# A change to a kernel

A Trainium2 kernel in raw Bass. Each change is traced through the code before it is run; then its result is given, and at the end why.

## The inputs

From the reference program:

~~~python
D_MODEL = 1024
BATCH = 1
SEQ = 512
DEPTH = 2
HEAD_DIM = 64
FOX_HEADS = 6
DIFF_HEADS = 4
DIFF_QK_DIM = 32
DIFF_V_DIM = 64
DSA_HEADS = 6
DSA_KV_DIM = 64
IDX_HEADS = 4
IDX_DIM = 64
DSA_TOPK = 256
ROPE_THETA = 500000.0
ROPE_FRACTION = 4
Q_BLOCK = 128
NORM_EPS = 1e-6
FFN_HIDDEN = -(-8 * D_MODEL // (3 * 256)) * 256
MIX_WIDTH = FOX_HEADS * HEAD_DIM + DIFF_HEADS * DIFF_V_DIM + DSA_HEADS * HEAD_DIM
SPLIT_SIZES = (
    FOX_HEADS * HEAD_DIM,
    FOX_HEADS * HEAD_DIM,
    FOX_HEADS * HEAD_DIM,
    FOX_HEADS,
    DIFF_HEADS * 2 * DIFF_QK_DIM,
    DIFF_HEADS * 2 * DIFF_QK_DIM,
    DIFF_HEADS * DIFF_V_DIM,
    DSA_HEADS * HEAD_DIM,
    DSA_KV_DIM,
    DSA_KV_DIM,
    IDX_HEADS * IDX_DIM,
    IDX_DIM,
    IDX_HEADS,
)
IN_WIDTH = sum(SPLIT_SIZES)
DEPTH_2 = 1
CHUNK = 64
LEFT_CHUNKS = 8
BAND = LEFT_CHUNKS + 1
ATTN_HEADS = 8
D_ATTN = ATTN_HEADS * HEAD_DIM
MAX_REL = 256
REL_FUTURE = CHUNK - 1
N_REL = REL_FUTURE + MAX_REL + 1
N_BRANCH = 2
def setup_inputs(seed=0):
    out = dict(first_inputs(seed))
    for name, value in second_inputs(seed + 1).items():
        if name != "x":
            out[name + "_2"] = value
    return out
def setup_inputs(seed=0):
    import zlib
    import numpy as np
    out = dict(_drawn_inputs(seed))
    spreads = {}
    factors = {'fox_qn': 5.565,
     'fox_kn': 5.888,
     'diff_qn': 3.655,
     'diff_kn': 3.068,
     'diff_subln': 3.412,
     'dsa_qn': 8.0,
     'dsa_kn': 5.714,
     'mix_norm_gain_2': 3.372,
     'b_gate_2': 5.967,
     'q_gain_2': 8.0,
     'k_gain_2': 8.0,
     'rel_bias_2': 3.531,
     'ssm_lambda_re_2': 64.0,
     'ssm_lambda_im_2': 3.157,
     'ssm_b_re_2': 3.153,
     'ssm_b_im_2': 3.804,
     'ssm_c_re_2': 3.437,
     'ssm_c_im_2': 3.564,
     'b_glu_2': 26.963,
     'group_bias_2': 35.522,
     'expert_bias_2': 36.451,
     'ffn_norm_gain_2': 5.537}
    for name, (base, spread) in spreads.items():
        noise = np.random.default_rng([zlib.crc32(name.encode()), seed]).standard_normal(out[name].shape)
        drawn = base * np.exp(spread * noise) if base else spread * noise
        out[name] = __import__('jax').numpy.asarray(drawn.astype(out[name].dtype))
    for name, factor in factors.items():
        out[name] = (out[name] * factor).astype(out[name].dtype)
    return out
~~~

## The kernel

This version passes the check below. Parts that the changes do not touch are left out, as marked.

~~~python
import math
from contextlib import ExitStack
import concourse.bass as bass
from concourse import mybir
F32 = mybir.dt.float32
F32R = mybir.dt.float32r
ALU = mybir.AluOpType
ACT = mybir.ActivationFunctionType
AX = mybir.AxisListType.X
P = 128
SEQ = 512
TB = SEQ // P
D = 1024
KD = D // P
DEPTH = 2
# ... lines 16 to 19 left out
HEAD = 64
FOX = 6
DIFF = 4
# ... lines 23 to 39 left out
ST = GROUPS * STATE // P
# ... lines 41 to 44 left out
ROUTES = MOE_G + EXPERTS
CHOSEN = 2
# ... lines 47 to 50 left out
C_ID, C_TRI, C_ONE, C_CHUNK, C_CAUSAL = 0, P, 2 * P, 3 * P, 4 * P
C_ROPE = C_CAUSAL + SEQ
# ... lines 53 to 66 left out
        self.nc, self.ctx = nc, ctx
    def sb(self, name, shape, dt=F32, ctx=None, side=None):
        return (ctx or self.ctx).enter_context(self.nc.sbuf_tensor(name + self.tag, shape, dt, side=side))
    def psum(self, name, shape, ctx):
        return ctx.enter_context(self.nc.psum_tensor(name + self.tag, shape, F32))
    def sem(self, name, ctx):
        s = ctx.enter_context(self.nc.semaphore(name + self.tag))
        self.to_clear.append(s)
        return s
# ... lines 76 to 86 left out
    def link(ins):
        count[0] += 1
        ins.then_inc(sem, 1)
        engine.wait_ge(sem, count[0])
# ... lines 91 to 97 left out
def pairs(engine, n, step, peel_last=False):
# ... lines 99 to 107 left out
def transpose_split(core, name, src, hi, lo, tiles, gain=None, gain_dram=None, norm=False, ahead=None, rows=None):
    nc = core.nc
    with ExitStack() as st:
# ... lines 111 to 125 left out
        turned = core.sem(f"{name}_turned", st)
        hi_done = core.sem(f"{name}_hi_done", st)
        lo_done = core.sem(f"{name}_lo_done", st)
        ident = core.const[:, C_ID:C_ID + P]
        with nc.Block() as block:
# ... lines 131 to 149 left out
            def _(act):
                if norm:
                    for t in range(0, TB, 2):
                        nc.scalar.activation(scratch[t][:], src[:, t, :], ACT.Square,
                                             accum_out=ss[:, t:t + 1]).then_inc(squared, 1)
                if gain is not None:
                    act.wait_ge(gain_in, 16)
                for k in range(tiles):
# ... lines 158 to 160 left out
                    else:
                        nc.scalar.activation(hi[:, k, :], banks[k % 4][:], ACT.Copy,
                                             scale=gain[:, k:k + 1]).then_inc(hi_done, 1)
            @block.vector
            def _(dve):
                if norm:
                    for t in range(1, TB, 2):
                        nc.vector.tensor_tensor_reduce(out=scratch[t][:], in0=src[:, t, :], in1=src[:, t, :], scale=1.0,
                                                       scalar=0.0, op0=ALU.mult, op1=ALU.add,
                                                       accum_out=ss[:, t:t + 1]).then_inc(squared_dve, 1)
# ... lines 171 to 191 left out
            def _(pe):
                def turn(k, t):
                    last = nc.tensor.transpose(banks[k % 4][:, t * P:(t + 1) * P], xs[:, t, k * P:(k + 1) * P], ident)
                    if t == TB - 1:
                        last.then_inc(turned, 1)
# ... lines 197 to 206 left out
class FirstChunks:
    def __init__(self, core, name, chunk_dram, ctx):
        self.core, self.dram = core, chunk_dram
# ... lines 210 to 214 left out
    def split_hi(self, act):
        act.wait_ge(self.loaded[0], 16)
        self.core.nc.scalar.copy(self.core.w_hi[0][:], self.core.raw[0][:]).then_inc(self.hi_done, 1)
# ... lines 218 to 221 left out
class NextNorm:
    def __init__(self, core, name, slots, gain_row, banks, ctx):
        self.core, self.slots, self.gain_row, self.banks = core, slots, gain_row, banks
        self.gain_in, self.squared, self.rooted, self.scaled, self.turned, self.hi_done, self.lo_done = (
            core.sem(f"{name}_{n}", ctx) for n in ("gain_in", "squared", "rooted", "scaled", "turned", "hi_done", "lo_done"))
# ... lines 227 to 229 left out
        bank = self.banks[2 * (t % 2) + h][:].rearrange("p (k n) -> p k n", n=P)
        cut = (slice(None), slice(4 * h, 4 * h + 4), slice(t * P, (t + 1) * P))
        return bank, self.core.h_hi[cut], self.core.h_lo[cut]
    def square(self, act, t):
        if t >= 2:
            act.wait_ge(self.turned, 2 * (t - 1))
        self.core.nc.scalar.activation(self.slots[t % 2], self.core.x[:, t, :], ACT.Square,
                                       accum_out=self.core.norm_ss[:, t:t + 1]).then_inc(self.squared, 1)
    def root(self, pool, t):
        s_t = self.core.norm_ss[:, t:t + 1]
        pool.wait_ge(self.squared, t + 1)
        self.core.nc.gpsimd.tensor_scalar(s_t, s_t, 1.0 / D, NORM_EPS, ALU.mult, ALU.add).then_inc(self.rooted, 1)
# ... lines 242 to 244 left out
    def scale(self, dve, t):
# ... lines 246 to 250 left out
    def turn(self, pe, t):
# ... lines 252 to 254 left out
        for h in range(2):
# ... lines 256 to 259 left out
            last.then_inc(self.turned, 1)
    def hi(self, act, t):
        for h in range(2):
            bank, hi, _ = self.half(t, h)
            act.wait_ge(self.turned, 2 * t + h + 1)
            self.core.nc.scalar.copy(hi, bank).then_inc(self.hi_done, 1)
# ... lines 266 to 270 left out
class RouteNorm(NextNorm):
# ... lines 272 to 283 left out
    def out(self, act, t):
        for h in range(2):
            act.wait_ge(self.turned, 2 * t + h + 1)
# ... lines 287 to 289 left out
            self.core.nc.scalar.copy(self.turned_rows[t % 2][:, 4 * h:4 * h + 4, :], bank).then_inc(self.lo_done, 1)
# ... lines 291 to 298 left out
    def biased(self, dve):
        dve.wait_ge(self.summed, TB)
        bias = bcast(self.core.par2[:, G_BIAS:G_BIAS + ROUTES].unsqueeze(1), [P, TB, ROUTES])
        self.core.nc.vector.tensor_tensor(self.core.logit[:], self.logit_ps[:, 0:TB * ROUTES].rearrange("p (t r) -> p t r", t=TB),
                                          bias, ALU.add)
def feed_forward(core, name, groups, w_gate, w_up, w_down, next_chunk, next_gain):
# ... lines 305 to 307 left out
    with ExitStack() as st:
# ... lines 309 to 334 left out
        with nc.Block() as block:
# ... lines 336 to 364 left out
            def _(act):
                def hidden(g, s):
# ... lines 367 to 371 left out
                    for b in range(HB):
                        act.wait_ge(prod_done, HB * g + b + 1)
                        nc.scalar.copy(hid_hi[s][:, b, :], act_t[:, b, :]).then_inc(hid_hi_done, 1)
                def split(g, s, m, sem):
# ... lines 376 to 383 left out
                    nc.scalar.copy(hi_w, raw).then_inc(hi_done, 1)
# ... lines 385 to 501 left out
HEADS = FOX + 2 * DIFF + DSA
STEPS = HEADS * TB
DIF0, DSA0 = FOX, FOX + 2 * DIFF
UNIT_SLOT = tuple(u % 4 for u in range(12)) + (4, 5, 0, 1, 2, 3, 0, 1)
UNITS = 2 * FOX + 4 + 4
TOP_EARLY = 3
NORMED = (1, 2, 3, 4, 6, 7, 9, 10)
DENSE = {}
for _n, _x in enumerate((c, t, part) for c in range(5, MIX_IN) for t in range(TB) for part in range(len(PARTS))):
    DENSE.setdefault(_n // 3 if _n < 36 else 12 + (_n - 36) * 11 // 12, []).append(_x)
UNIT_AT = {4: 4, 5: 5, 8: 6, 9: 7, 12: 8, 13: 9, 16: 10, 17: 11, 18: 12, 20: 13, 26: 14, 28: 15, 44: 16, 45: 17, 51: 18, 56: 19}
# ... lines 513 to 515 left out
SEARCH_AT = {_n: _j for _j, _n in enumerate(_m for _m in range(44) if _m % TB < 2 or _m in (22, 26, 30, 34))}
LAST = STEPS + 4
TURN_AT = {45: 0, 46: 1, 48: 2, 55: 3, 65: 4, 68: 5, 77: 6, LAST: 7}
OUT_AT = {}
# ... lines 520 to 525 stand in the diff
    if a < DSA0:
        g, m = divmod(a - DIF0, 4)
        return 2 * FOX + 2 * g, 2 * FOX + 2 * g + 1, DIFF_D * m, DIFF_D * (m + 1)
    p, m = divmod(a - DSA0, 2)
    return (16, 17, 19)[p], 18, HEAD * m, HEAD * (m + 1)
def stack_step(e):
    a = DIF0 + e
    turned = max(n for n, u in UNIT_AT.items() if u in (head_units(a) if a < DSA0 else head_units(a)[:1]))
    return max(turned + 1, TB * (a - 1) if e >= 2 else 0)
def stack_parts(e):
    return 8 if e < 2 * DIFF else 2
def mixer(core, w, layer):
# ... lines 538 to 544 left out
    with ExitStack() as st:
# ... lines 546 to 549 left out
        o_flat = core.sb("mix_out", [P, TB * D], ctx=st)
# ... lines 551 to 559 left out
        z, e, lf = (core.sb(f"forget_{n}", [P, TB, FOX], ctx=st) for n in "zel")
        work = core.sb("topk_work", [P, sum((i + 1) * P for i in BLK)], ctx=st)
        best = core.sb("topk_best", [P, TB, 8], ctx=st)
        prob = [core.sb(f"prob{i}", [P, (i + 1) * P], ctx=st) for i in range(TB)]
# ... lines 564 to 571 stand in the diff
        sub_gain = core.sb("subln_gain", [P, HEAD], ctx=st)
        sub = [core.sb(f"subln_ss{m}", [P, TB * 2], ctx=st) for m in range(2)]
        s_ps = [core.psum(f"s_ps{b}", [P, SEQ], st) for b in range(3)]
        t_ps = [core.psum(f"t_ps{b}", [P, SEQ], st) for b in range(2)]
# ... lines 576 to 581 stand in the diff
        relu = prob_t
        od = dqk[:].rearrange("p t (m d) -> p t m d", d=HEAD)
        o_hi, o_lo = h_hi, h_lo
        offs = {i: sum((b + 1) * P for b in range(1, i)) for i in BLK}
        top = {i: work[:, offs[i]:offs[i] + (i + 1) * P] for i in BLK}
        ident = const[:, C_ID:C_ID + P]
        rope = const[:, C_ROPE:C_ROPE + TB * ROPE_COLS].rearrange("p (t c) -> p t c", t=TB)
        spent = fqk[:].rearrange("p t h d -> p (t h d)")[:, D:D + 4 * SEQ].bitcast(F32R).rearrange("p (s n) -> p s n", n=SEQ)
        u_hi, u_lo = ([v_[:] for v_ in u_m] + [spent[:, 2 * m + s, :] for s in range(2)] for m, u_m in enumerate((u_hi, u_lo)))
        def sem(name):
            return core.sem(f"mix_{name}", st)
        par_in, w_loaded = sem("par_in"), [sem("w_in0"), sem("w_in1")]
        norm = NextNorm(core, "n2", [sqk[:].rearrange("p t d -> p (t d)")[:, n * D:(n + 1) * D] for n in range(2)],
                        fqk[:].rearrange("p t h d -> p (t h d)")[:, 0:D], [s_ps[0], s_ps[1], s_ps[2], t_ps[0]], st)
# ... lines 596 to 600 left out
        masked, found, taken = sem("masked"), sem("found"), sem("taken")
        zed, logged, lf_done, c_sum, c_done, ones = (sem(n) for n in ("zed", "logged", "lf_done", "c_sum", "c_done", "ones"))
# ... lines 603 to 610 stand in the diff
        order = [("dense", n) for n in range(3 * TB)] + [("idx", n) for n in range(3)]
        order += [("dense", n) for n in range(3 * TB, 5 * TB - 1)] + [("unit", 0), ("unit", 1), ("dense", 5 * TB - 1), ("unit", 2), ("unit", 3)]
# ... lines 613 to 617 left out
        place = {key: n for n, key in enumerate(order)}
# ... lines 619 to 621 left out
            return {"dense": evicted, "idx": idx_out, "unit": unit_out, "ot": ot_lo, "out": added}[kind], i + 1
        def chunk_used(c):
# ... lines 624 to 631 stand in the diff
                a, b = ((0, 2), (2, FOX), (FOX, FOX + 4), (FOX + 4, 2 * FOX))[c - 1]
                return fqk[:, :, a:b, 0:HEAD], b - a, HEAD
# ... lines 634 to 637 left out
        def stacks_in(e):
            return stacked[e % 2], 16 * sum(stack_parts(d) for d in range(e % 2, e + 1, 2))
        def unit_rows(u):
            return FOXW if u < 2 * FOX else P
        with nc.Block() as block:
            @block.sync
            def _(sp):
                sp.dma_start(par[:], w["params"][layer].partition_broadcast(P)).then_inc(par_in, 16)
                sp.dma_start(core.lam_init[:], w["lam"][layer].partition_broadcast(P)).then_inc(par_in, 16)
# ... lines 647 to 651 left out
                def copy_rows(e, dst, half, src, rows):
                    to = slice(half * (rows.stop - rows.start), (half + 1) * (rows.stop - rows.start))
                    sp.dma_start(dst[to, :].bitcast(F32), src[rows, :].bitcast(F32)).then_inc(stacked[e % 2], 16)
                def stack_rows(e):
                    qu, ku, r0, r1 = head_units(DIF0 + e)
                    q, k = UNIT_SLOT[qu], UNIT_SLOT[ku]
                    sp.wait_ge(unit_lo, max(qu, ku) + 1 if e < 2 * DIFF else qu + 1)
                    if e >= 2:
                        sp.wait_ge(scored, TB * (DIF0 + e - 1))
# ... lines 661 to 669 left out
                for n in range(LAST + 1):
                    if UNIT_AT.get(n - 1) == 2 * FOX - 1:
                        sp.wait_ge(unit_turned, 2 * FOX)
# ... lines 673 to 684 left out
            def _(pool):
# ... lines 686 to 699 left out
                def unit(u):
                    r, s = unit_rows(u), UNIT_SLOT[u]
                    pool.wait_ge(unit_out, u + 1)
                    if s in UNIT_SLOT[:u]:
# ... lines 704 to 707 left out
                        else:
                            pool.wait_ge(*stacks_in(user - DIF0 - 1))
                            pool.wait_ge(*stacks_in(user - DIF0))
# ... lines 711 to 715 left out
                nc.gpsimd.memset(fqk[:, :, 0:FOX, HEAD + 1:HEAD + 2], 1.0).then_inc(ones, 1)
                nc.gpsimd.memset(fqk[:, :, FOX:2 * FOX, HEAD:HEAD + 1], 1.0).then_inc(ones, 1)
# ... lines 718 to 730 left out
                for n in range(LAST + 1):
# ... lines 732 to 736 left out
                    if n - 1 in MIX_AT:
                        m = MIX_AT.index(n - 1)
                        pool.wait_ge(sub_meaned, m + 1)
                        nc.gpsimd.tensor_tensor(sub[m][:], sub[m][:], half[:, 0:2 * TB], ALU.pow).then_inc(sub_rooted, 1)
# ... lines 741 to 746 left out
            def _(act):
                def split_hi(c, h):
# ... lines 749 to 754 left out
                    nc.scalar.copy(w_hi[s][:, cols], w_raw[s][:, cols]).then_inc(hi_done, 1)
# ... lines 756 to 791 left out
                def unit_out_of(u):
# ... lines 793 to 800 left out
                    nc.scalar.activation(unit_in[u % 2][0:r, :], bank("unit", u)[0:r, :], ACT.Copy,
                                         scale=core.gain_t[0:r, col:col + 1]).then_inc(unit_out, 1)
                def relu_of(i):
                    for h in range(IDX):
# ... lines 805 to 808 left out
                        nc.scalar.activation(relu[m % 2][:, 0:(i + 1) * P], s_ps[m % 3][:, 0:(i + 1) * P], ACT.Relu,
                                             scale=HEAD ** -0.5).then_inc(relued, 1)
# ... lines 811 to 827 stand in the diff
                    for t in range(TB):
                        evict(c, t)
                        if c == 0 and t == 0:
                            act.wait_ge(dotted, 1)
                            nc.scalar.activation(dots[:], dots[:], ACT.Exp).then_inc(lam_exped, 1)
# ... lines 833 to 836 left out
                    if c == 1:
# ... lines 838 to 840 left out
                        nc.scalar.activation(e[:], e[:], ACT.Exp, scale=-1.0).then_inc(logged, 1)
                        act.wait_ge(logged, 2)
                        nc.scalar.activation(e[:], e[:], ACT.Ln, bias=1.0).then_inc(logged, 1)
                for m, dst in enumerate((iq_t[0], iq_t[1], ik_t)):
                    act.wait_ge(idx_turned, m + 1)
                    nc.scalar.copy(dst, bank("idx", m)[:]).then_inc(idx_out, 1)
# ... lines 847 to 856 left out
                        for u in (0, 1) if t == TB - 2 else (2, 3):
                            unit_out_of(u)
# ... lines 859 to 865 stand in the diff
                    if n in TURN_AT:
                        k = TURN_AT[n]
                        act.wait_ge(ot_turned, k + 1)
                        nc.scalar.copy(o_hi[:, k, :], bank("ot", k)[:]).then_inc(ot_hi, 1)
                    for c, t, part in DENSE.get(n, ()):
                        if part == len(PARTS) - 1:
                            evict(c, t)
                    if n in SQUARE_AT:
# ... lines 874 to 880 stand in the diff
                    for c in SPLIT_AT:
                        if 0 <= n - SPLIT_AT[c] < 2:
# ... lines 883 to 890 left out
            def _(dve):
# ... lines 892 to 915 left out
                def normalise(p, part):
                    v, heads, d = group(p)
                    turned = NORMED[p] >= 6
# ... lines 919 to 960 left out
                def score_max(n):
                    a, i = divmod(n, TB)
                    s = s_ps[n % 3][:, 0:(i + 1) * P]
                    if n == DSA0 * TB:
                        dve.wait_ge(masked, 6)
                    bias = top[i] if a >= DSA0 and i else const[:, C_ROPE - (i + 1) * P:C_ROPE]
                    dve.wait_ge(scored, n + 1)
                    nc.vector.memset(spare[:, i:i + 1], 0.0)
                    nc.vector.tensor_tensor_reduce(out=s, in0=s, in1=bias, scale=-(DIFF_D if DIF0 <= a < DSA0 else HEAD) ** -0.5,
# ... lines 970 to 988 stand in the diff
                                            bcast(inv_sum[:].unsqueeze(2), [P, TB, HEAD]), ALU.mult).then_inc(stored, 1)
# ... lines 990 to 993 left out
                nc.vector.tensor_reduce(dots[:], prod, AX, ALU.add).then_inc(dotted, 1)
                dve.wait_ge(lam_exped, 1)
                link(nc.vector.tensor_tensor(lam[:], dots[:, 1:2], dots[:, 0:1], ALU.subtract))
                link(nc.vector.tensor_tensor(lam[:], lam[:], core.lam_init[:, 0:1], ALU.subtract))
# ... lines 998 to 1000 left out
                fb = par[:, PAR["fox_fb"]:PAR["fox_fb"] + FOX].unsqueeze(1)
                nc.vector.tensor_tensor(z[:], idx[:, :, IDX_W + IDX:IDX_ALL], bcast(fb, [P, TB, FOX]), ALU.add).then_inc(zed, 1)
# ... lines 1003 to 1015 left out
                c_of = o_ps[:, 0:TB * FOX].rearrange("p (t h) -> p t h", t=TB).unsqueeze(3)
                nc.vector.tensor_scalar(fqk[:, :, 0:FOX, HEAD:HEAD + 1], c_of, HEAD ** 0.5, None, ALU.mult).then_inc(c_done, 1)
                nc.vector.tensor_scalar(fqk[:, :, FOX:2 * FOX, HEAD + 1:HEAD + 2], c_of, -HEAD ** 0.5, None, ALU.mult).then_inc(c_done, 1)
# ... lines 1019 to 1026 left out
                for r in range(TOP_EARLY):
                    find(r)
                    take(r)
# ... lines 1030 to 1040 stand in the diff
                        dve.wait_ge(ot_hi, k + 1)
                        nc.vector.tensor_tensor(o_lo[:, k, :], bank("ot", k)[:], o_hi[:, k, :].bitcast(F32),
# ... lines 1043 to 1049 left out
                        (take if SEARCH_AT[n] % 2 else find)(TOP_EARLY + SEARCH_AT[n] // 2)
                    if n == TB * (TOPK // 8 - TOP_EARLY):
# ... lines 1052 to 1063 stand in the diff
                        sq = squares[:, 0:TB * 2 * HEAD].rearrange("p (m d) -> p m d", d=HEAD)
                        link(nc.vector.tensor_reduce(sub[m][:], sq, AX, ALU.add))
                        nc.vector.tensor_scalar(sub[m][:], sub[m][:], 1.0 / HEAD, NORM_EPS, ALU.mult, ALU.add).then_inc(sub_meaned, 1)
                    if n - 3 in MIX_AT:
                        m = MIX_AT.index(n - 3)
                        even = od[:, :, 4 * m:4 * m + 4:2, :]
                        dve.wait_ge(sub_rooted, m + 1)
                        r = sub[m][:].rearrange("p (t m) -> p t m", t=TB).unsqueeze(3)
                        link(nc.vector.tensor_tensor(even, even, bcast(r, [P, TB, 2, HEAD]), ALU.mult))
                        c0 = (FOX + 2 * m) * HEAD
                        dst = o[:, :, c0:c0 + 2 * HEAD].rearrange("p t (m d) -> p t m d", d=HEAD)
                        nc.vector.tensor_tensor(dst, even, bcast(sub_gain[:].unsqueeze(1).unsqueeze(1), [P, TB, 2, HEAD]),
                                                ALU.mult).then_inc(sub_done, 1)
# ... lines 1077 to 1092 left out
            def _(pe):
# ... lines 1094 to 1118 left out
                def turn_unit(u):
# ... lines 1120 to 1128 left out
                    for t in range(TB):
# ... lines 1130 to 1132 left out
                        elif u < 16:
                            c0 = 256 * (u % 2) + P * ((u - 12) // 2)
                            last = nc.tensor.transpose(b[:, cols], dqk[:, t, c0:c0 + P], ident)
                        else:
                            c0 = P * {16: 0, 17: 1, 18: 3, 19: 2}[u]
                            last = nc.tensor.transpose(b[:, cols], sqk[:, t, c0:c0 + P], ident)
                    last.then_inc(unit_turned, 1)
                def score_idx(i):
                    for h in range(IDX):
# ... lines 1142 to 1144 left out
                        nc.tensor.matmul(s_ps[m % 3][:, 0:(i + 1) * P], iq_t[h // 2][r, i * P:(i + 1) * P],
                                         ik_t[r, 0:(i + 1) * P], start=True, stop=True).then_inc(idx_scored, 1)
                def score(n):
# ... lines 1148 to 1153 stand in the diff
                            pe.wait_ge(unit_lo, max(qu, ku) + 1)
                        q, k = UNIT_SLOT[qu], UNIT_SLOT[ku]
                        nc.tensor.matmul(s, u_hi[q][rows, cols], u_hi[k][rows, 0:width], start=True, stop=False)
                        nc.tensor.matmul(s, u_lo[q][rows, cols], u_hi[k][rows, 0:width], start=False, stop=False)
                        nc.tensor.matmul(s, u_hi[q][rows, cols], u_lo[k][rows, 0:width], start=False, stop=True).then_inc(scored, 1)
                        return
                    q_s, k_s = stack[2 * ((a - DIF0) % 2)], stack[2 * ((a - DIF0) % 2) + 1]
                    if i == 0:
                        pe.wait_ge(*stacks_in(a - DIF0))
                    if a < DSA0:
                        nc.tensor.matmul(s, q_s[:, cols], k_s[:, 0:width], start=True, stop=True).then_inc(scored, 1)
                    else:
                        if i == 0:
                            pe.wait_ge(unit_lo, max(qu, ku) + 1)
                        k = UNIT_SLOT[ku]
# ... lines 1169 to 1199 stand in the diff
                    b = claim("ot", k)
# ... lines 1201 to 1207 stand in the diff
                def out(m):
                    g, t, c = m // 8, m % 8 // 2, m % 2
# ... lines 1210 to 1215 left out
                    for k in range(2):
                        for n, (aw, ww) in enumerate(((o_hi, w_k[0]), (o_lo, w_k[0]), (o_hi, w_k[1]))):
# ... lines 1218 to 1241 left out
                for t in range(TB):
                    for part in range(len(PARTS)):
                        dense(4, t, part)
                    if t >= TB - 2:
                        for u in (0, 1) if t == TB - 2 else (2, 3):
# ... lines 1247 to 1253 stand in the diff
                    if n in UNIT_AT:
                        turn_unit(UNIT_AT[n])
# ... lines 1256 to 1258 left out
                        dense(c, t, part)
                    for m in OUT_AT.get(n, ()):
# ... lines 1261 to 1267 stand in the diff
def first_block(core, w, layer):
    with ExitStack() as lay:
# ... lines 1270 to 1277 left out
F_GATE, F_GLU, F_D, FEATURE_COLS = 0, 2 * D // P, 2 * D // P + SQT, 2 * D // P + 2 * SQT
# ... lines 1279 to 1303 left out
def second_mixer(core, w, last):
# ... lines 1305 to 1309 left out
    with ExitStack() as st:
# ... lines 1311 to 1315 left out
        lam = core.sb("lambda", [P, 2 * ST], ctx=st)
# ... lines 1317 to 1322 left out
        neg_max = core.sb("neg_max2", [P, TB], ctx=st)
        spare = core.sb("spare2", [P, TB], ctx=st)
        row_sum = [core.sb(f"row_sum2_{s}", [P, TB], ctx=st) for s in range(2)]
        inv_sum = core.sb("inv_sum2", [P, TB], ctx=st)
# ... lines 1327 to 1342 left out
        fill, s_ps, t_ps, o_ps = banks[0:2], banks[2:5], banks[5:7], banks[7]
# ... lines 1344 to 1363 left out
        bias = [rel_bias[:, SEQ * s:SEQ * (s + 1)] for s in range(2)]
# ... lines 1365 to 1368 left out
        prob = [probs[:, P * (i * (i + 1) // 2):P * ((i + 1) * (i + 2) // 2)] for i in range(TB)]
        prob_t = [probs[:, 10 * P + SEQ * s:10 * P + SEQ * (s + 1)] for s in range(2)]
# ... lines 1371 to 1380 left out
        ident = const[:, C_ID:C_ID + P]
# ... lines 1382 to 1385 left out
        def sem(name):
            return core.sem(f"two_{name}", st)
# ... lines 1388 to 1398 left out
        in_turned, in_out, bu, mixed, tabled, turned_back, y_summed, y_out, y_saved, y_back, y_done, gelued = (
            sem(n) for n in ("in_turned", "in_out", "bu", "mixed", "tabled", "turned_back", "y_summed", "y_out", "y_saved",
# ... lines 1401 to 1403 left out
        bias_done, scored, maxed, exped, turned = (sem(n) for n in ("bias_done", "scored", "maxed", "exped", "turned"))
        pt_dve, pt_act, valued, inverted, stored = (sem(n) for n in ("pt_dve", "pt_act", "valued", "inverted", "stored"))
# ... lines 1406 to 1441 left out
        def dve_copies(n):
            return sum(1 for m in range(n) if m % TB < 2)
        def heads_of(p):
            return (q, keys)[p // 2][:, :, p % 2 * 256:(p % 2 + 1) * 256]
        with nc.Block() as block:
            @block.sync
            def _(sp):
# ... lines 1449 to 1452 left out
                sp.dma_start(lam[:], w["lambda2"]).then_inc(rates_in, 16)
# ... lines 1454 to 1494 left out
                for j in range(HEADS2):
                    if j >= 2:
                        sp.wait_ge(maxed, TB * (j - 1))
                    sp.dma_start(bias[j % 2], w["rel"][j]).then_inc(bias_in[j % 2], 16)
# ... lines 1499 to 1510 left out
                sp.wait_ge(valued, REL_STEPS)
                sp.wait_ge(x_out, 16)
                for t in range(TB):
                    for c in range(2):
                        sp.dma_start(x_old[t][c], core.x_save[:, t * D + c * 512:t * D + (c + 1) * 512]).then_inc(x_back, 16)
# ... lines 1516 to 1604 left out
            def _(act):
                def split_hi(c, h):
# ... lines 1607 to 1612 left out
                    nc.scalar.copy(w_hi[s][:, cols], w_raw[s][:, cols]).then_inc(hi_done, 1)
# ... lines 1614 to 1617 left out
                def evict_qkv(n):
# ... lines 1619 to 1623 left out
                    nc.scalar.copy((q, keys, v)[m // 2][:, t, m % 2 * 256:(m % 2 + 1) * 256], bank("qkv", n)[:, 0:256]).then_inc(qkv_out, 1)
                def evict_gate(f):
# ... lines 1626 to 1631 left out
                    nc.scalar.activation(gate(f), bank("gate", f)[:], ACT.Identity,
                                         bias=feature2[:, F_GATE + f:F_GATE + f + 1]).then_inc(gate_out, 1)
# ... lines 1634 to 1641 left out
                def evict_unit(u):
# ... lines 1643 to 1648 left out
                    nc.scalar.activation(unit_in[u % 2], bank("unit", u)[:], ACT.Copy,
                                         scale=gain_t[:, u % 2:u % 2 + 1]).then_inc(unit_out, 1)
                def exp(n):
# ... lines 1652 to 1657 left out
                    nc.scalar.activation(prob[i], s_ps[n % 3][:, 0:(i + 1) * P], ACT.Exp, bias=neg_max[:, i:i + 1],
                                         scale=-1.0, accum_out=row_sum[a % 2][:, i:i + 1]).then_inc(exped, 1)
                def copy_pt(n):
                    width = (n % TB + 1) * P
# ... lines 1662 to 1735 left out
                for n in range(REL_LAST + 1):
# ... lines 1737 to 1752 left out
                    if n in REL_GLU:
                        f = REL_GLU[n]
                        act.wait_ge(summed, sums["glu", f])
                        nc.scalar.activation(glu_in[:, f, :], bank("glu", f)[:], ACT.Identity,
                                             bias=feature2[:, F_GLU + f:F_GLU + f + 1]).then_inc(glu_out, 1)
# ... lines 1758 to 1798 left out
            def _(dve):
# ... lines 1800 to 1823 left out
                def score_max(n):
# ... lines 1825 to 1830 left out
                    nc.vector.tensor_tensor_reduce(out=s, in0=s, in1=bias[a % 2][:, (TB - 1 - i) * P:SEQ], scale=-1.0,
                                                   scalar=-NEG * 10, op0=ALU.add, op1=ALU.min,
                                                   accum_out=neg_max[:, i:i + 1]).then_inc(maxed, 1)
                def copy_pt(n):
                    width = (n % TB + 1) * P
# ... lines 1836 to 2046 left out
            def _(pe):
# ... lines 2048 to 2140 left out
                def score(n):
                    a, i = divmod(n, TB)
                    qs, ks = a // 2 * 2 % 4, (a // 2 * 2 + 1) % 4
                    width, cols, rows = (i + 1) * P, slice(i * P, (i + 1) * P), slice(HEAD * (a % 2), HEAD * (a % 2 + 1))
# ... lines 2145 to 2150 left out
                def turn_probs(n):
                    pe.wait_ge(exped, n + 1)
                    if n >= 2:
                        copies = dve_copies(n - 1)
# ... lines 2155 to 2161 left out
                def value(n):
                    a, i = divmod(n, TB)
                    copies = dve_copies(n + 1)
# ... lines 2165 to 2235 left out
class ExpertWeights:
    def __init__(self, core, w, ctx):
        self.w = w
        self.core, self.ctx = core, ctx
# ... lines 2240 to 2255 left out
    def second(self):
# ... lines 2257 to 2262 left out
def route(core, w, rows, w_moe, four, one, slot, slot_f, count, spill_of, old):
    nc = core.nc
    with ExitStack() as st:
# ... lines 2266 to 2277 left out
        exped = core.sem("route_exped", st)
# ... lines 2279 to 2282 left out
        g_exp, one_g, pos, e_sel, prob, one_1, one_2, left = (four[:, n] for n in range(8))
# ... lines 2284 to 2412 left out
        ident = core.const[:, C_ID:C_ID + P]
# ... lines 2414 to 2672 left out
def combine(core, share, slot, out):
    nc = core.nc
    x = core.x
    old = core.used_sems()
    with ExitStack() as st:
        got = [[core.sb(f"moe_got{n}{t}", [P, D], ctx=st) for t in range(TB)] for n in range(CHOSEN)]
        fetched = [[core.sem(f"moe_fetched{n}{t}", st) for t in range(TB)] for n in range(CHOSEN)]
        added = core.sem("moe_added", st)
        stored = core.sem("stored", st)
        out_t = out.rearrange("a (t p) d -> p (a t) d", p=P)
        with nc.Block() as block:
            @block.gpsimd
            def _(pool):
                for t in range(TB):
                    for n in range(CHOSEN):
                        nc.gpsimd.indirect_dma_start(
                            out=got[n][t][:], out_offset=None, in_=core.moe_out[:, :],
                            in_offset=bass.IndirectOffsetOnAxis(ap=slot[:, n, t:t + 1], axis=0)).then_inc(fetched[n][t], 16)
                for s in old:
                    nc.gpsimd.sem_clear(s)
            @block.vector
            def _(dve):
                for t in range(TB):
                    for n in range(CHOSEN):
                        dve.wait_ge(fetched[n][t], 16)
                        if n:
                            dve.wait_ge(added, CHOSEN * t + n)
                        nc.vector.scalar_tensor_tensor(x[:, t, :], got[n][t][:], share[:, n, t:t + 1], x[:, t, :],
                                                       ALU.mult, ALU.add).then_inc(added, 1)
            @block.sync
            def _(sp):
                for t in range(TB):
                    sp.wait_ge(added, CHOSEN * (t + 1))
                    sp.dma_start(out_t[:, t, :], x[:, t, :]).then_inc(stored, 16)
                sp.wait_ge(stored, 16 * TB)
# ... lines 2708 to 2715 left out
        share = core.sb("moe_share", [P, CHOSEN, TB], ctx=b)
# ... lines 2717 to 2729 left out
        core = Core(nc, ctx)
        core.x = core.sb("x", [P, TB, D])
        core.const = core.sb("const", [P, C_COLS])
        core.par2 = core.sb("par2", [P, PAR2_COLS])
        core.feature2 = core.sb("feature2", [P, FEATURE_COLS])
        core.logit = core.sb("route_logit", [P, TB, ROUTES])
        core.h_save = nc.dram_tensor("h_save", [SEQ, D], F32, kind="Internal").ap()
        core.norm_ss, core.norm_rstd, core.norm_half = (core.sb(f"norm_{n}", [P, TB]) for n in ("ss", "rstd", "half"))
        core.moe_in = nc.dram_tensor("moe_in", [SLOTS, D], F32, kind="Internal").ap()
        core.x_save = nc.dram_tensor("x_save", [P, TB * D], F32, kind="Internal").ap()
        core.u_save = nc.dram_tensor("u_save", [SSM, SEQ], F32, kind="Internal").ap()
        core.y_save = nc.dram_tensor("y_save", [SSM, SEQ], F32, kind="Internal").ap()
        core.spread = nc.dram_tensor("spread", [SSM, SPREAD], F32, kind="Internal").ap()
        core.moe_out = nc.dram_tensor("moe_out", [SLOTS, D], F32, kind="Internal").ap()
        pers = ctx.enter_context(ExitStack())
        core.h_hi, core.h_lo = (core.sb(f"h_{n}", [P, KD, SEQ], F32R, ctx=pers) for n in ("hi", "lo"))
        core.w_hi, core.w_lo = ([core.sb(f"w_{n}{s}", [P, KD * MIX_WIDTH], F32R, ctx=pers) for s in range(2)] for n in ("hi", "lo"))
        core.raw = [core.sb(f"w_raw{s}", [P, KD * MIX_WIDTH], ctx=pers) for s in range(2)]
# ... lines 2748 to 2751 left out
        core.tag = ""
# ... lines 2753 to 2845 left out
    lam = np.array([[0.8 - 0.6 * math.exp(-0.3 * l), 1 - (0.8 - 0.6 * math.exp(-0.3 * l))] for l in range(DEPTH)], np.float32)
# ... lines 2847 to 2904 left out
~~~

## The check

Each version is built for the chip and then run in the instruction-level simulator with its race detector on. The run must end, and the outputs must be finite and agree with the reference within bounds. A version can fail by a data race, a semaphore race, a deadlock, NaN or inf, wrong values, a read of memory that it has not written, or a refusal by the build. The simulator fills memory that was never written with NaN and refuses most reads of bytes that still belong to an earlier tile. The race detector takes semaphore waits and drains, with what follows from them, as order. Queue order serves between TensorE's matmuls and transposes, except in the row-tile case below; on another engine it does not order a compute instruction's write after an earlier compute instruction's read, whatever the distance. It also counts as data races, when nothing orders them, two engines on one PSUM bank and 32-partition quadrant, reads included; two matmuls from different row tiles of one tiling mode into one bank and quadrant; and two Pool instructions in which different Q7 cores both read or both write the same 16 partitions, the cores being counted from each operand's start partition. A wait on an engine's compute instruction covers its earlier compute instructions. Most reads of SBUF or PSUM bytes last written under another tensor's name are refused, padding included.

## Change 1, to the kernel above

~~~diff
--- before.py
+++ after.py
@@ -520,6 +520,9 @@
 for _n in range(8 * MIX_OUT):
     OUT_AT.setdefault(47 + 3 * _n // 2 if _n < 8 * (MIX_OUT - 1) else LAST, []).append(_n)
 MIX_AT = (50, 60)
+FIRST_MAP = {a for a in range(DIF0, DSA0) if (a - DIF0) % 2 == 0}
+TURNED = [n for n in range(STEPS) if n // TB not in FIRST_MAP]
+RANK = {n: r for r, n in enumerate(TURNED)}
 def head_units(a):
     if a < DIF0:
         return 2 * a, 2 * a + 1, 0, FOXW
@@ -564,8 +567,10 @@
         prob_t = [core.sb(f"prob_t{s}", [P, SEQ], ctx=st) for s in range(2)]
         neg_max = core.sb("neg_max", [P, TB], ctx=st)
         spare = core.sb("mix_spare", [P, 8], ctx=st)
-        row_sum = [core.sb(f"row_sum{s}", [P, TB], ctx=st) for s in range(2)]
+        row_sum = [core.sb(f"mix_row_sum{s}", [P, TB], ctx=st) for s in range(4)]
         inv_sum = core.sb("inv_sum", [P, TB], ctx=st)
+        first_sum = core.sb("first_sum", [P, TB], ctx=st)
+        share = core.sb("map_share", [P, TB], ctx=st)
         prod = rope_a[:, 0:2 * DIFF_D].rearrange("p (m d) -> p m d", m=2)
         dots = core.sb("lam_dots", [P, 2], ctx=st)
         lam = core.sb("lam", [P, 1], ctx=st)
@@ -576,6 +581,7 @@
         o_ps = core.psum("o_ps", [P, TB * HEAD], st)
         fill = [core.psum(f"fill_ps{b}", [P, SEQ], st) for b in range(2)]
         o = o_flat[:].rearrange("p (t d) -> p t d", t=TB)
+        prob_first = [o[:, 2:3, D - P:D], o[:, 0:2, D - P:D], o[:, 0:3, D - 2 * P:D - P], o[:, 0:TB, D - 3 * P:D - 2 * P]]
         idx = o_flat[:, 0:TB * IDX_ALL].rearrange("p (t d) -> p t d", t=TB)
         iq_t = [o_flat[:, TB * IDX_ALL + n * SEQ:TB * IDX_ALL + (n + 1) * SEQ] for n in range(2)]
         ik_t = o_flat[:, TB * IDX_ALL + 2 * SEQ:TB * IDX_ALL + 3 * SEQ]
@@ -603,8 +609,8 @@
         unit_turned, unit_out, unit_hi, unit_lo = (sem(n) for n in ("unit_turned", "unit_out", "unit_hi", "unit_lo"))
         scored, maxed, exped, turned = sem("scored"), sem("maxed"), sem("exped"), sem("turned")
         pt_dve, pt_act, valued, stored, inverted = (sem(n) for n in ("pt_dve", "pt_act", "valued", "stored", "inverted"))
-        dotted, lam_exped, mixed, sub_squared, sub_meaned, sub_rooted, sub_done = (
-            sem(n) for n in ("dotted", "lam_exped", "mixed", "sub_squared", "sub_meaned", "sub_rooted", "sub_done"))
+        dotted, lam_exped, shared, combined, sub_squared, sub_meaned, sub_rooted, sub_done = (
+            sem(n) for n in ("dotted", "lam_exped", "map_shared", "combined", "sub_squared", "sub_meaned", "sub_rooted", "sub_done"))
         ot_turned, ot_hi, ot_lo = sem("ot_turned"), sem("ot_hi"), sem("ot_lo")
         out_summed, added, chain = sem("out_summed"), sem("added"), sem("chain")
         stacked = [sem("stacked0"), sem("stacked1")]
@@ -624,8 +630,12 @@
             return (summed, TB * (c + 1)) if c < MIX_IN else (out_summed, 8 * (c - MIX_IN + 1))
         def split(c, h):
             return 2 * (c - 1) + h + 1
-        def dve_copies(n):
-            return sum(1 for m in range(n) if m % TB < 2)
+        def copied(n):
+            return (pt_dve if n % TB < 2 else pt_act), sum(1 for m in TURNED if m <= n and (m % TB < 2) == (n % TB < 2))
+        def stores(a):
+            return len([b for b in range(a) if b not in FIRST_MAP])
+        def combines(n):
+            return sum(1 for m in range(n + 1) if DIF0 <= m // TB < DSA0 and m in RANK)
         def group(p):
             c = NORMED[p]
             if c < 5:
@@ -811,17 +821,23 @@
                 def exp(n):
                     a, i = divmod(n, TB)
                     act.wait_ge(maxed, n + 1)
-                    if a:
-                        act.wait_ge(turned, n - TB + 1)
-                    if a >= 2:
-                        act.wait_ge(stored, a - 1)
-                    nc.scalar.activation(prob[i][:], s_ps[n % 3][:, 0:(i + 1) * P], ACT.Exp, bias=neg_max[:, i:i + 1],
-                                         scale=-1.0, accum_out=row_sum[a % 2][:, i:i + 1]).then_inc(exped, 1)
+                    if a >= 4:
+                        act.wait_ge(stored, stores(a - 3) + (a - 4 in FIRST_MAP))
+                    if a in FIRST_MAP:
+                        dst, scores = prob_first[i], s_ps[n % 3][:, 0:(i + 1) * P].rearrange("p (b n) -> p b n", n=P)
+                        if a > DIF0:
+                            act.wait_ge(combined, combines(n - TB))
+                    else:
+                        dst, scores = prob[i][:], s_ps[n % 3][:, 0:(i + 1) * P]
+                        if a:
+                            act.wait_ge(turned, max(RANK[m] for m in TURNED if m < n and m % TB == i) + 1)
+                    nc.scalar.activation(dst, scores, ACT.Exp, bias=neg_max[:, i:i + 1],
+                                         scale=-1.0, accum_out=row_sum[a % 4][:, i:i + 1]).then_inc(exped, 1)
                 def copy_pt(n):
-                    width = (n % TB + 1) * P
-                    act.wait_ge(turned, n + 1)
-                    act.wait_ge(valued, n - 1)
-                    nc.scalar.copy(prob_t[n % 2][:, 0:width], t_ps[n % 2][:, 0:width]).then_inc(pt_act, 1)
+                    width, r = (n % TB + 1) * P, RANK[n]
+                    act.wait_ge(turned, r + 1)
+                    act.wait_ge(valued, r - 1)
+                    nc.scalar.copy(prob_t[r % 2][:, 0:width], t_ps[r % 2][:, 0:width]).then_inc(pt_act, 1)
                 for h in range(2):
                     split_hi(1, h)
                 for c in range(3):
@@ -859,7 +875,7 @@
                 for n in range(LAST + 1):
                     if 1 <= n <= STEPS:
                         exp(n - 1)
-                    if 2 <= n < STEPS + 2 and (n - 2) % TB >= 2:
+                    if n - 2 in RANK and (n - 2) % TB >= 2:
                         copy_pt(n - 2)
                     if n in UNIT_AT:
                         unit_out_of(UNIT_AT[n])
@@ -874,7 +890,7 @@
                         square(SQUARE_AT[n])
                     if n in MIX_AT:
                         m = MIX_AT.index(n)
-                        act.wait_ge(mixed, 2 * m + 2)
+                        act.wait_ge(stored, stores(DIF0 + 4 * m + 4))
                         act.wait_ge(sq_summed, len(NORMED))
                         nc.scalar.activation(squares[:, 0:TB * 2 * HEAD].rearrange("p (t m d) -> p t m d", t=TB, d=HEAD),
                                              od[:, :, 4 * m:4 * m + 4:2, :], ACT.Square).then_inc(sub_squared, 1)
@@ -970,19 +986,30 @@
                                                    scalar=-NEG * 10, op0=ALU.add, op1=ALU.min,
                                                    accum_out=neg_max[:, i:i + 1]).then_inc(maxed, 1)
                 def copy_pt(n):
-                    width = (n % TB + 1) * P
-                    dve.wait_ge(turned, n + 1)
-                    if n >= 2:
-                        dve.wait_ge(valued, n - 1)
-                    nc.vector.tensor_copy(prob_t[n % 2][:, 0:width], t_ps[n % 2][:, 0:width]).then_inc(pt_dve, 1)
+                    width, r = (n % TB + 1) * P, RANK[n]
+                    dve.wait_ge(turned, r + 1)
+                    if r >= 2:
+                        dve.wait_ge(valued, r - 1)
+                    nc.vector.tensor_copy(prob_t[r % 2][:, 0:width], t_ps[r % 2][:, 0:width]).then_inc(pt_dve, 1)
+                def combine(n):
+                    a, i = divmod(n, TB)
+                    if i == 0:
+                        dve.wait_ge(exped, n)
+                        link(nc.vector.tensor_scalar(first_sum[:], row_sum[(a - 1) % 4][:], lam[:], None, ALU.mult))
+                    dve.wait_ge(exped, n + 1)
+                    link(nc.vector.reciprocal(share[:, i:i + 1], row_sum[a % 4][:, i:i + 1]))
+                    nc.vector.tensor_tensor(share[:, i:i + 1], share[:, i:i + 1], first_sum[:, i:i + 1], ALU.mult).then_inc(shared, 1)
+                    dve.wait_ge(shared, combines(n))
+                    second = prob[i][:].rearrange("p (b n) -> p b n", n=P)
+                    nc.vector.scalar_tensor_tensor(second, second, share[:, i:i + 1], prob_first[i], ALU.mult, ALU.add).then_inc(combined, 1)
                 def store(a):
-                    dve.wait_ge(valued, TB * (a + 1))
-                    nc.vector.reciprocal(inv_sum[:], row_sum[a % 2][:]).then_inc(inverted, 1)
-                    dve.wait_ge(inverted, a + 1)
+                    dve.wait_ge(valued, RANK[TB * a + TB - 1] + 1)
+                    nc.vector.reciprocal(inv_sum[:], row_sum[(a - 1 if DIF0 <= a < DSA0 else a) % 4][:]).then_inc(inverted, 1)
+                    dve.wait_ge(inverted, stores(a) + 1)
                     if a < DIF0:
                         dst = o[:, :, a * HEAD:(a + 1) * HEAD]
                     elif a < DSA0:
-                        dst = od[:, :, a - DIF0, :]
+                        dst = od[:, :, a - 1 - DIF0, :]
                     else:
                         dst = o[:, :, (a - DIFF) * HEAD:(a - DIFF + 1) * HEAD]
                     nc.vector.tensor_tensor(dst, o_ps[:].rearrange("p (t d) -> p t d", t=TB),
@@ -1030,11 +1057,13 @@
                     if r == 0:
                         normalise(2, 0)
                 for n in range(LAST + 1):
-                    if n >= 7 and n % TB == 3 and n < STEPS + 4:
+                    if n % TB == 3 and n - 4 in RANK:
                         store((n - 7) // TB)
                     if n < STEPS:
                         score_max(n)
-                    if 2 <= n < STEPS + 2 and (n - 2) % TB < 2:
+                    if n - 1 in RANK and DIF0 <= (n - 1) // TB < DSA0:
+                        combine(n - 1)
+                    if n - 2 in RANK and (n - 2) % TB < 2:
                         copy_pt(n - 2)
                     if n in TURN_AT:
                         k = TURN_AT[n]
@@ -1052,12 +1081,6 @@
                         dve.wait_ge(taken, 3 * (TOPK // 8))
                         for i in BLK:
                             nc.vector.tensor_scalar(top[i], top[i], TAKEN_EDGE, NEG, ALU.is_ge, ALU.mult).then_inc(masked, 1)
-                    if n in MIX_AT:
-                        m = MIX_AT.index(n)
-                        dve.wait_ge(stored, DIF0 + 4 * m + 4)
-                        for h in range(4 * m, 4 * m + 4, 2):
-                            nc.vector.scalar_tensor_tensor(od[:, :, h, :], od[:, :, h + 1, :], lam[:], od[:, :, h, :],
-                                                           ALU.mult, ALU.add).then_inc(mixed, 1)
                     if n - 1 in MIX_AT:
                         m = MIX_AT.index(n - 1)
                         dve.wait_ge(sub_squared, m + 1)
@@ -1148,6 +1171,8 @@
                     a, i = divmod(n, TB)
                     qu, ku, r0, r1 = head_units(a)
                     width, rows, cols = (i + 1) * P, slice(r0, r1), slice(i * P, (i + 1) * P)
+                    if n >= 3:
+                        pe.wait_ge(exped, n - 2)
                     s = s_ps[n % 3][:, 0:width]
                     if a < DIF0:
                         if i == 0:
@@ -1169,31 +1194,26 @@
                         nc.tensor.matmul(s, q_s[:, cols], u_hi[k][:, 0:width], start=True, stop=False)
                         nc.tensor.matmul(s, q_s[:, cols], u_lo[k][:, 0:width], start=False, stop=True).then_inc(scored, 1)
                 def turn_probs(n):
-                    i = n % TB
-                    pe.wait_ge(exped, n + 1)
-                    if n >= 2:
-                        copies = dve_copies(n - 1)
-                        if (n - 2) % TB < 2:
-                            pe.wait_ge(pt_dve, copies)
-                        else:
-                            pe.wait_ge(pt_act, n - 1 - copies)
+                    i, r = n % TB, RANK[n]
+                    if DIF0 <= n // TB < DSA0:
+                        pe.wait_ge(combined, combines(n))
+                    else:
+                        pe.wait_ge(exped, n + 1)
+                    if r >= 2:
+                        pe.wait_ge(*copied(TURNED[r - 2]))
                     for b in range(i + 1):
-                        last = nc.tensor.transpose(t_ps[n % 2][:, b * P:(b + 1) * P], prob[i][:, b * P:(b + 1) * P], ident)
+                        last = nc.tensor.transpose(t_ps[r % 2][:, b * P:(b + 1) * P], prob[i][:, b * P:(b + 1) * P], ident)
                     last.then_inc(turned, 1)
                 def value(n):
                     a, i = divmod(n, TB)
-                    copies = dve_copies(n + 1)
-                    if i < 2:
-                        pe.wait_ge(pt_dve, copies)
-                    else:
-                        pe.wait_ge(pt_act, n + 1 - copies)
+                    pe.wait_ge(*copied(n))
                     if i == 0:
                         if a:
-                            pe.wait_ge(stored, a)
+                            pe.wait_ge(stored, stores(a))
                         pe.wait_ge(evicted, TB * (1 + (4 if a < 2 else 5 if a < DIF0 else 8 if a < DSA0 else 10)))
                     v = a if a < DIF0 else FOX + (a - DIF0) // 2 if a < DSA0 else FOX + DIFF
                     for b in range(i + 1):
-                        last = nc.tensor.matmul(o_ps[:, i * HEAD:(i + 1) * HEAD], prob_t[n % 2][:, b * P:(b + 1) * P],
+                        last = nc.tensor.matmul(o_ps[:, i * HEAD:(i + 1) * HEAD], prob_t[RANK[n] % 2][:, b * P:(b + 1) * P],
                                                 val[:, b, v, :], start=b == 0, stop=b == i)
                     last.then_inc(valued, 1)
                 def turn_out(k):
@@ -1201,7 +1221,7 @@
                     if FOX <= 2 * k < FOX + DIFF:
                         pe.wait_ge(sub_done, k - FOX // 2 + 1)
                     else:
-                        pe.wait_ge(stored, 2 * k + 2 if 2 * k < FOX else 2 * k + 2 + DIFF)
+                        pe.wait_ge(stored, 2 * k + 2)
                     for t in range(TB):
                         last = nc.tensor.transpose(b[:, t * P:(t + 1) * P], o[:, t, k * P:(k + 1) * P], ident)
                     last.then_inc(ot_turned, 1)
@@ -1247,7 +1267,7 @@
                             turn_unit(u)
                 pe.wait_ge(relued, 3 * IDX)
                 for n in range(LAST + 1):
-                    if 2 <= n < STEPS + 2:
+                    if n - 2 in RANK:
                         turn_probs(n - 2)
                     if n < STEPS:
                         score(n)
@@ -1261,7 +1281,7 @@
                         out(m)
                         if n == LAST and m % 8 == 5:
                             norm.turn(pe, 0)
-                    if 3 <= n < STEPS + 3:
+                    if n - 3 in RANK:
                         value(n - 3)
                 for t in range(1, TB):
                     norm.turn(pe, t)
~~~

### Trace

1. Hunks in order.
- `FIRST_MAP`, `TURNED` and `RANK` are new. With HEADS = 20, STEPS = 80, DIF0 = 6 and DSA0 = 14, `FIRST_MAP` is {6, 8, 10, 12} and `TURNED` has 64 entries.
- `row_sum` becomes four [P, 4] buffers; `first_sum` and `share` are added.
- `prob_first` is four views of `o`.
- Semaphore `mixed` goes; `map_shared` and `combined` come.
- `copied`, `stores` and `combines` replace `dve_copies`.
- ACT: `exp` and `copy_pt` change waits and slots, and the square at `MIX_AT` now waits on `stored`.
- DVE: `copy_pt` and `store` change, `combine` is added and the mixing block is removed.
- PE: `score` gains an `exped` wait; `turn_probs`, `value` and `turn_out` are recounted, and the loop bounds use `RANK`.

2. Arithmetic. The old form was P1V/s1 + lam·P2V/s2. The new `share` is lam·s1/s2, the buffer becomes P2·share + P1, and `store` divides by `row_sum[(a - 1) % 4]`, which is s1. These agree. For a = 7 the combine reads `row_sum[2]` and `row_sum[3]`, and the store reads `row_sum[2]`. Both maps use the same `v = FOX + (a - DIF0) // 2`. `lam` is dots1 − dots0 − init, already negative, as the old addition used it.

3. Do the `prob_first` views overlap one another or live `o` columns? View 0 is t = 2, columns 896–1023; view 1 is t = 0–1, same columns; view 2 is t = 0–2, columns 768–895; view 3 is t = 0–3, columns 640–767. They are disjoint. Fox stores use columns 0–383 and the subln output uses 384–639. DSA stores begin at 640.
Store(14) writes columns 640–703 over view 3, which combine(55) read on the same engine. It first waits `valued` for head 14, and PE's `turn_probs(55)` had waited `combined` 16, so that is ordered.

4. The older `idx`, `iq_t` and `ik_t` views share `o_flat`. Does exp(24) overwrite them early? It waits `maxed` 25, covering earlier DVE work. DVE had waited `scored` 25, covering PE's index matmuls and, through `pe.wait_ge(relued, 3 * IDX)`, ACT's relu work. The tensor name stays `mix_out`. Some uses of `o_flat`, possibly by `squares`, are in left-out lines; the printed lines show no conflict.

5. Shapes. `second` is [P, i+1, 128]; the views have 1, 2, 3 and 4 blocks for i = 0 to 3. The score slice is rearranged to the same shape. ACT may read PSUM and write strided SBUF, and the accumulator sums the free dimension into [P, 1]. In `scalar_tensor_tensor` both tensor inputs start at partition 0, and the scalar is an fp32 [P, 1], so the Trainium skill's rule about different start quadrants is not met.

6. `exp` against reuse of `prob[i]`. For n = 28, the last turned step with i = 0 is m = 20, rank 20, so it waits `turned` 21. For n = 36 it is m = 28, rank 24, so 25. Turning waited on `combined`, so the in-place DVE write is covered too. For n = 56, m = 52 is turned at PE step 54 while exp(56) stands at ACT step 57.
First maps: exp(32) waits `combined` at `combines(28)` = 1, the reader of view 0. exp(24) needs no such wait. Every view is written four steps before its first read.

7. `row_sum` reuse. At a = 4 the wait is stores(1) = 1, head 0. At a = 10, slot 2 held head 6, read by combine(28) and store(7); the wait is stores(7) + 1 = 7, which includes head 7. At a = 11 it is stores(8) = 7. At a = 14 it is 8 + 1 = 9, head 11, stored at DVE step 51. At a = 17 it is 10, head 13. Each covers the last reader.

8. Removing PE's per-step exp wait could expose `s_ps[n % 3]`. The added `pe.wait_ge(exped, n - 2)` means exp(n−3) is done, the last reader of that bank. `neg_max[:, i]` is rewritten by `score_max(n + 4)` after `scored` n+5, hence after `exped` n+3, past exp(n).

9. `combine` on one queue. `link` waits after `first_sum` and after the reciprocal, and `shared` counts 1 to 16 by `combines(n)`. Could `share[:, 0]` be rewritten in combine(36) while combine(28)'s last instruction still reads it? combine(36) waits `exped` 37, which covers exp(32), which waited `combined` 1. For i = 3, combine(39) waits `exped` 40, covering exp(35), which waited `combined` 4. `first_sum` is last read by instructions counted in `shared`, already waited. The old `lam` result is covered by the `exped` wait through `maxed`.

10. `t_ps` and `prob_t` by rank. Four ranks per head keep parity. Rank 23 is n = 23 and rank 24 is n = 28. `turn_probs(28)` waits `copied(22)`, ACT's twelfth copy, freeing bank 0. `copy_pt(28)` waits `valued` 23, freeing `prob_t[0]`. `value(28)` waits `pt_dve` 13, which is 12 for heads 0–5 plus one. The last, n = 79, has rank 63 and value waits `pt_act` 32. These equal the totals.

11. `store`: step 35 gives n−4 = 31 in `RANK`, head 7; step 31 gives 27, absent. `inverted` waits stores(7) + 1 = 7, correct after six Fox heads. `value(28)` waits `stored` 6 before rewriting `o_ps`. `od` slots are 0, 2, 4 and 6, the only ones the norm reads. The `dqk` transposes end by PE step 28, and store(7) at step 35 is behind PE through `valued`.

12. The removed block carried waits. ACT's square now waits stores(10) = 8 at step 50 and stores(14) = 10 at step 60; those stores stand at DVE steps 43 and 59. The second wait also covers the first reduction of `squares` at step 51. `turn_out`: k = 5 waits 12, which is 6 + 4 + 2, heads through 15; k = 7 waits 16, the total.

13. Cycle check, step n = 29: PE turns nothing for 27, and score(29) needs `exped` 27. DVE does score_max(29), then combine(28) waits `exped` 29, which ACT gives from `maxed` 29 at DVE step 28. At step 30, PE's turn of 28 waits `combined` 1, already issued at DVE step 29. Of PE's turns, ACT's exp(28) needs only `turned` 21. No loop closes. At step 53, PE's turn of 51 needs combine(51) at DVE step 52, likewise earlier.

14. At the end, `norm.turn` uses the s banks and `t_ps[0]`; turn_probs(79) waited `exped` 80 and value(78) waited the copy from `t_ps[0]`. Space growth is four tiny tensors, and one semaphore is added net. Left-out waits on `valued`, `turned` or `stored`, if any, cannot be examined.

15. No printed line yields a fault. The riskiest new access is the reuse of `o` columns 640–1023 for first-map probabilities. Against the later DSA store it closes at `pe.wait_ge(combined, combines(n))` followed by `dve.wait_ge(valued, RANK[TB * a + TB - 1] + 1)`, and against the earlier index data at `act.wait_ge(maxed, n + 1)`. The forecast is a pass, with the left-out uses of `o_flat` and of the recounted semaphores as the remaining doubt.

Verdict before the run: it passes the check (chance of passing: 80 in 100).

### Result

The version passed the check. It also gave the right result on a Trainium2 chip.

## Why change 1 passed

A near version failed with a data race:

~~~text
PsumBankConflict: PSUM bank conflict (core 0): PE WRITE(s_ps1_0) and the earlier Activation READ(s_ps1_0) both use PSUM bank 1, partitions 0-31, and nothing orders them: the earlier instruction is Activation instruction #158 and engine PE is only synchronized with Activation instructions through #156.
Prior Instruction I-950 : ACT Activation wait:S[mix_stored_0]>=3 out=[dt.float32@mix_out_0_set+896:[[4096, 128], [1024, 2], [1, 128]], dt.float32@mix_row_sum2_0_set+1:[[4, 128], [1, 1]]] in=[dt.float32@s_ps1_0_set:[[512, 128], [1, 256]], dt.float32@neg_max_0_set+1:[[4, 128], [1, 1]], -1, 0] func=ActivationFunctionType.Exp  update:S[mix_exped_0]++1
[cut]
~~~

From that version to this one:

~~~diff
--- before.py
+++ after.py
@@ -1172,4 +1172,6 @@
                     qu, ku, r0, r1 = head_units(a)
                     width, rows, cols = (i + 1) * P, slice(r0, r1), slice(i * P, (i + 1) * P)
+                    if n >= 3:
+                        pe.wait_ge(exped, n - 2)
                     s = s_ps[n % 3][:, 0:width]
                     if a < DIF0:
~~~

In raw Bass order between engines comes only from semaphore waits and drains, with what follows from them. By the message and the Trainium skill's PSUM page, two engines on one bank and quadrant must be ordered.

Before the change, PE step n ran `turn_probs(n - 2)`, whose `pe.wait_ge(exped, n + 1)` meant exped n−1 before `score(n)` rewrote `s_ps[n % 3]`; the last reader, exp(n−3), needs only exped n−2. The change skips first-map heads in `turn_probs`, and the second-map heads wait on `combined`. The added `pe.wait_ge(exped, n - 2)` in `score` restores the order.

The near version lacks just those lines. Its ACT instruction reads 256 columns of `s_ps1`, writes `mix_out` at +896 and `row_sum2`, and waits `stored` 3. That is exp(25): head 6, i = 1, stores(3) = 3. The unnamed PE write is likely score(28), since 28 % 3 = 1. PE step 28 turns no probabilities, because 26 belongs to head 6. The last cover is likely `value(23)`'s wait on ACT's `copy_pt(23)`, which stands after exp(24) but before exp(25); this would explain score(27) escaping.

The passing version also gave the right result on a chip; the near version on a chip is not run.

The trace in hindsight. Step 8 decided it: it asked about the lost exp wait and closed it with the line the near version lacks.

False in step 8: "hence after `exped` n+3"; where step n+2 belongs to a first map, score(n+4) waits only exped n+2, still past exp(n); elsewhere turn_probs(n+2) does give n+3. False in step 10: "ACT's twelfth copy"; heads 0–4 give ten, so step 22 is the eleventh. False in step 13: "PE's turn of 51 needs combine(51)"; 51 // 4 = 12 is a first map, so neither exists.

Step 15 named the reuse of `o` as riskiest, while the near failure lay in `s_ps`. Steps 4 and 14 rested partly on left-out lines; the pass settles those doubts in the simulator.

To carry over. When a change makes some loop trips skip a stage, list each wait that stage carried and check that the later writer of every shared PSUM bank still waits for the bank's last reader.
